# A change to a kernel

A Trainium2 kernel in Tile. Each change is traced through the code before it is run; then its result is given, and at the end why.

## The inputs

From the reference program:

~~~python
D_MODEL = 1024
BATCH = 1
SEQ = 512
DEPTH = 1
NSA_HEADS = 8
NSA_KV_GROUPS = 2
NSA_REP = NSA_HEADS // NSA_KV_GROUPS
NSA_HEAD_DIM = 64
CMP_LEN = 32
CMP_STRIDE = 16
SLC_LEN = 64
SLC_TOPK = 8
WIN_LEN = 512
Q_BLK = 128
SEL_Q_BLK = 64
FORCE_SCORE = 1.0e4
NEG = -1.0e30
GDN_HEADS = 4
GDN_HEAD_DIM = 128
GDN_CONV = 4
GDN_CHUNK = 64
FFN_DIM = 2816
FFN_CONV = 3
DEEPNORM_ALPHA = (2.0 * DEPTH) ** 0.25
DEEPNORM_BETA = (8.0 * DEPTH) ** -0.25
LN_EPS = 1e-5
RMS_EPS = 1e-6
NSA_Q_W = NSA_HEADS * NSA_HEAD_DIM
NSA_KV_W = NSA_KV_GROUPS * NSA_HEAD_DIM
GDN_W = GDN_HEADS * GDN_HEAD_DIM
IN_WIDTHS = (NSA_Q_W, NSA_KV_W, NSA_KV_W, NSA_KV_W, NSA_KV_W, NSA_KV_W, NSA_KV_W,
             3 * NSA_HEADS, 3 * GDN_W, GDN_HEADS, GDN_HEADS, GDN_W, 2 * D_MODEL)
IN_WIDTH = sum(IN_WIDTHS)
kernel_name = "nsa_gdn_gated_hybrid_deepnorm"
~~~

The reference program's inputs, by name, type and shape:

~~~text
x: float32 [1, 512, 1024]
w_in: float32 [1, 1024, 5408]
nsa_cmp_pos: float32 [1, 2, 32, 64]
nsa_cmp_w1: float32 [1, 2, 2048, 64]
nsa_cmp_w2: float32 [1, 2, 64, 64]
w_nsa_out: float32 [1, 512, 1024]
gdn_conv_w: float32 [1, 4, 1536]
gdn_a_log: float32 [1, 4]
gdn_dt_bias: float32 [1, 4]
gdn_norm_w: float32 [1, 128]
w_gdn_out: float32 [1, 512, 1024]
w_o: float32 [1, 1024, 1024]
ln1_g: float32 [1, 1024]
ln1_b: float32 [1, 1024]
ffn_w_up: float32 [1, 1024, 5632]
ffn_conv_w: float32 [1, 3, 5632]
ffn_w_down: float32 [1, 2816, 1024]
ln2_g: float32 [1, 1024]
ln2_b: float32 [1, 1024]
~~~

## The kernel

This version passes the check below. Parts that the changes do not touch are left out, as marked.

~~~python
import itertools
import math
from contextlib import ExitStack
import numpy as np
import concourse.bass as bass
import concourse.tile as tile
from concourse import mybir
from concourse._compat import with_exitstack
F32 = mybir.dt.float32
F32R = mybir.dt.float32r
AF = mybir.ActivationFunctionType
OP = mybir.AluOpType
AX = mybir.AxisListType
PSUM = bass.MemoryType.PSUM
S = 512
D = 1024
KD = 8
# ... lines 18 to 20 left out
NF = 22
NP = NF // 2
# ... lines 23 to 61 left out
def layout(a):
# ... lines 63 to 65 left out
    units = lambda w: w.reshape(w.shape[0] // 128, 128, w.shape[1] // 128, 128).transpose(2, 1, 0, 3)
    w_in = g("w_in")[0]
    widths = (512, 128, 128, 128, 128, 128, 128, 24, 1536, 4, 4, 512, 2048)
    at = np.cumsum((0,) + widths)
    col = [w_in[:, at[i]:at[i + 1]] for i in range(13)]
    q, ck, cv, sk, sv, wk, wv, ng, qkv, be, de, gg, mg = col
    tiles = []
    for h in range(4):
        for i in (1, 0, 2):
            tiles.append(qkv[:, i * 512 + h * 128:i * 512 + (h + 1) * 128])
        tiles.append(gg[:, h * 128:(h + 1) * 128])
    tiles += [ck, cv]
    for i in (slice(0, 64), slice(64, 128)):
        tiles.append(np.concatenate([sk[:, i], wk[:, i]], axis=1))
# ... lines 80 to 85 left out
    up = units(g("ffn_w_up")[0]).reshape(2, NF, 128, 8, 128).transpose(1, 2, 0, 3, 4)
    w1 = g("nsa_cmp_w1")[0].reshape(2, 16, 2, 64, 64).transpose(2, 3, 1, 0, 4).reshape(128, 16, 2, 64)
    w2 = g("nsa_cmp_w2")[0]
    pos = g("nsa_cmp_pos")[0].reshape(2, 16, 2, 64).transpose(2, 3, 0, 1).reshape(128, 2, 16)
    ch = lambda w, n: w.reshape(w.shape[0], n, 128).transpose(2, 1, 0)
    gcw = ch(g("gdn_conv_w")[0], 12).reshape(128, 3, 4, 4)
    d = {
# ... lines 93 to 98 left out
        "w2": np.concatenate([np.concatenate([w2[0], w2[0]], axis=1),
                              np.concatenate([w2[1], w2[1]], axis=1)], axis=0),
        "pos": pos,
        "tiny": np.concatenate([gcw.reshape(128, 48), np.broadcast_to(g("gdn_a_log").reshape(1, 4), (128, 4)),
                                np.broadcast_to(g("gdn_dt_bias").reshape(1, 4), (128, 4)),
                                g("gdn_norm_w")[0].reshape(128, 1)], axis=1),
        "wm": wm.reshape(8, 128, 8, 128),
        "wo": g("w_o")[0].reshape(4, 2, 128, 2, 512).transpose(1, 2, 3, 0, 4),
        "up": up,
        "fcw": ch(g("ffn_conv_w")[0], 44),
        "down": g("ffn_w_down")[0].reshape(NF // 2, 2, 128, 2, 512).transpose(3, 0, 2, 1, 4),
        "lnr": np.stack([g("ln1_g")[0], g("ln1_b")[0], g("ln2_g")[0], g("ln2_b")[0]]),
    }
    return {k: np.ascontiguousarray(v) for k, v in d.items()}
LAG = 1
PRE = 150
LATE = 2500
SHIFT = {'q0': -145, 'a0': -3160, 'b0': -2897, 'a1': -1567, 'b1': -1214, 'a2': -669, 'q3': -440, 'j3': -2154, 'a4': -1760, 'g2': 2211, 'o2': -4563, 'i1': -138, 'b5': -1422, 'y2': 402, 'q1': -8014, 'g1': -1551, 'y3': 8737, 'y1': 59, 'b3': -1705, 'k0': 2, 'm2': -8060, 'g3': 1693, 'b6': 0, 'v2': -39, 'j1': -105, 'm0': -4343, 'b7': -399, 'o3': 198, 'y0': 69, 'q2': 1367, 'g4': -13060, 'm3': -869, 'v0': 51, 'j0': -3953, 'v1': 20, 'o1': -5670, 'v3': 718, 'o0': -2311, 'n2': -8069, 'g0': -2749, 'b2': 104, 'k1': -1999, 'j2': 125, 'p0': 153, 'a3': -126, 'm1': -2337, 'n3': -71, 'n1': -1122, 'i0': -1387, 'a5': -724, 'p1': -116, 'i2': -116, 'i3': 286, 'n0': -13, 'a6': -114, 'g5': 541, 'b4': 688, 'a7': 1553, 'w2': 6, 'w3': 139, 'w1': -1280, 'w0': 197, 'c': -18}
# ... lines 117 to 122 stand in the diff
def body(ctx: ExitStack, tc: tile.TileContext, d, out):
    nc = tc.nc
    V, A, G, PE = nc.vector, nc.scalar, nc.gpsimd, nc.tensor
    def E(name, h, d="V"):
        return {"V": V, "G": G, "A": A}[ENGINE.get(f"{name}{h}", d)]
    def bc(ap, shape):
        return ap.to_broadcast(shape)
    class Rows:
        def __init__(self, st, name, bufs, **kw):
            self.small = st.enter_context(tc.tile_pool(name=name + "_s", bufs=bufs, **kw))
            st.callback(self.fill)
            self.big = st.enter_context(tc.tile_pool(name=name, bufs=bufs, **kw))
            self.bufs, self.used = bufs, {}
        def tile(self, shape, dt, name, tag=None, bufs=None):
            kw = {"name": name}
            if tag is not None:
                kw["tag"] = tag
            if bufs is not None:
                kw["bufs"] = bufs
            n = 4 * math.prod(shape[1:])
            if n % 256 == 0:
                return self.big.tile(list(shape), dt, **kw)
            n, m = -(-n // 32) * 32, bufs or self.bufs
            self.used[tag or name] = max(n * m, self.used.get(tag or name, 0))
            return self.small.tile(list(shape), dt, **kw)
        def fill(self):
            left = -sum(self.used.values()) % 256
            if left:
                self.small.tile([128, left // 4], F32, name="rest")
    psum = lambda name, bufs: ctx.enter_context(tc.tile_pool(name=name, bufs=bufs, space=PSUM))
    for side, n in (("left", 128), ("right", 224)):
        edge = ctx.enter_context(tc.tile_pool(name="edge_" + side, bufs=1, side=side))
        edge.tile([128, n // 4], F32, name="edge_" + side)
    cp = Rows(ctx, "consts", 1)
    wp = ctx.enter_context(tc.tile_pool(name="stream", bufs=2))
    early = ExitStack()
    pool = lambda st, **kw: st.enter_context(tc.tile_pool(**kw))
    xp = pool(early, name="xp", bufs=1, side="left")
    ph1 = ExitStack()
    nsa = Rows(ph1, "nsa", 1, side="right")
    sp = Rows(ph1, "slots", 1, side="right")
    def slot(tag, name, shape=(128, 512), dt=F32):
        return sp.tile(list(shape), dt, name=name, tag=tag, bufs=BUFS[tag])
    ps1 = ExitStack()
    pg = ps1.enter_context(tc.tile_pool(name="pg", bufs=BUFS["pg"], space=PSUM))
    ps0 = ExitStack()
    pb = ps0.enter_context(tc.tile_pool(name="pb", bufs=1, space=PSUM))
    gps = lambda shape=(128, 512): pg.tile(list(shape), F32, name="gps")
    dps = lambda shape=(128, 512): pd.tile(list(shape), F32, name="dps")
    aps = lambda shape=(128, 512): pa.tile(list(shape), F32, name="aps")
    xh = xp.tile([128, KD, S], F32R, name="xh")
    xl = xp.tile([128, KD, S], F32R, name="xl")
    ess = ExitStack()
    es = pool(ess, name="es", bufs=1, side="left")
    def load_all():
        xr = [es.tile([128, S], F32, name=f"xr{k}") for k in range(KD)]
        raw = [es.tile([128, 2, 288], F32, name=f"wB{k}") for k in range(KD // 2)]
        for k in range(KD):
            n = 2 if k < 2 else 1
            for i in range(n):
                ts = slice(i * S // n, (i + 1) * S // n)
                nc.sync.dma_start(out=xr[k][:, ts], in_=d["xT"][:, k, ts])
                if i == 0 and k < 2:
                    nc.sync.dma_start(out=raw[0][:, k], in_=d["wB"][:, k, :])
                elif i == 0 and k % 2 == 0:
                    nc.sync.dma_start(out=raw[k // 2], in_=d["wB"][:, k:k + 2, :])
        return xr, [r[:, i] for r in raw for i in range(2)]
    def split_block(k, xr, raw):
        wh = wp.tile([128, 288], F32R, name="wh", bufs=BUFS["wh"])
        wl = wp.tile([128, 288], F32R, name="wl", bufs=BUFS["wl"])
        n = 2 if k < 2 else 1
        for i in range(n):
            ts = slice(i * S // n, (i + 1) * S // n)
            A.activation(xh[:, k, ts], xr[:, ts], AF.Copy)
            if i == 0:
                if k == 0:
                    V.tensor_copy(wh, raw)
                else:
                    A.activation(wh, raw, AF.Copy)
                V.tensor_tensor(wl, raw, wh.bitcast(F32), op=OP.subtract)
            V.tensor_tensor(xl[:, k, ts], xr[:, ts], xh[:, k, ts].bitcast(F32), op=OP.subtract)
        return wh, wl
    def split_w(src, shape, eng, first=A):
        raw = wp.tile(shape, F32, name="raw", bufs=BUFS["raw"])
        nc.sync.dma_start(out=raw, in_=src)
        half = shape[1] // 2
        hi, lo = [], []
        for i in range(2):
            r = raw[:, i * half:(i + 1) * half]
            wh = wp.tile([128, half] + list(shape[2:]), F32R, name="wh", bufs=BUFS["wh"])
            if first is A:
                A.activation(wh, r, AF.Copy)
            else:
                first.tensor_copy(wh, r)
            wl = wp.tile([128, half] + list(shape[2:]), F32R, name="wl", bufs=BUFS["wl"])
            eng.tensor_tensor(wl, r, wh.bitcast(F32), op=OP.subtract)
            hi += [wh[:, k] for k in range(half)]
            lo += [wl[:, k] for k in range(half)]
        return hi, lo
    def product(ps, w, m, n):
        (wh, wl), (mh_, ml_) = w, m
        first = None
        for k in range(n):
            i = PE.matmul(ps, wh[k], mh_(k), start=(k == 0), stop=False)
            first = first or i
            PE.matmul(ps, wh[k], ml_(k), start=False, stop=False)
            PE.matmul(ps, wl[k], mh_(k), start=False, stop=(k == n - 1))
        return first
    HOLD = {}
    dr = ctx.enter_context(tc.tile_pool(name="sums", bufs=1, space=bass.MemoryType.DRAM))
    wsum = [dr.tile([128, NP, S], F32, name=f"wsum{i}") for i in range(4)]
    osum = [dr.tile([128, TT, S], F32, name=f"osum{i}") for i in range(4)]
    FIRST = {}
    def sums_o():
        o = d["wo"]
        todo = [(0, o[0, :, 0], 0), (1, o[0, :, 1], 0), (0, o[0, :, 1], 1), (1, o[1, :, 1], 1), (2, osum[1], 0), (2, o[0, :, 0], 1),
# ... lines 239 to 244 stand in the diff
        return d["down"][c, :, :, r, :].rearrange("j p c -> p j c")
    def sums(n, after):
        todo = [[(0, w_block(0, 0), 0), (1, w_block(0, 1), 0)], [(0, w_block(0, 1), 1)], [(1, w_block(1, 1), 1)],
                [(2, wsum[1], 0)], [(2, w_block(0, 0), 1)], [(3, wsum[2], 0)], [(3, w_block(1, 0), 1)]][n]
        for to, src, add in todo:
            i = G.dma_start(out=wsum[to], in_=src, **({"accum_op": OP.add} if add else {}))
            tc.add_manual_dep(i.ins, after.ins.name, mybir.DependencyInfo(
                mybir.DependencyClass.NoSync, mybir.DependencyReason.SCHED_ONLY), reason="its predecessor has landed")
    def gemm_t(u, eng=None, after=None):
        w = split_w(d["wT"][u], [128, KD, 128], E("ws", u, "G"), E("wh", u, "A"))
        ps = gps()
        FIRST[u] = first = product(ps, w, (lambda k: xh[:, k, :], lambda k: xl[:, k, :]), KD)
        if after is not None:
            tc.add_manual_dep(first.ins, after.ins.name, mybir.DependencyInfo(
                mybir.DependencyClass.NoSync, mybir.DependencyReason.SCHED_ONLY), reason="its rows have no room before")
        return ps
    def rsqrt(o, i, n):
        G.tensor_tensor(o, i, minus_half[:, :n], op=OP.pow)
# ... lines 263 to 265 left out
    def token_major():
        pss = [pb.tile([128, 288], F32, name=f"pb{t}") for t in range(TT)]
        xr, raw = load_all()
        for k in range(KD):
            wh, wl = split_block(k, xr[k], raw[k])
            for t in range(TT):
                ts = slice(t * 128, (t + 1) * 128)
                PE.matmul(pss[t], xh[:, k, ts], wh, start=(k == 0), stop=False)
                PE.matmul(pss[t], xh[:, k, ts], wl, start=False, stop=False)
                PE.matmul(pss[t], xl[:, k, ts], wh, start=False, stop=(k == KD - 1))
        for t in range(TT):
            ps = pss[t]
            hi = vcat[:, t, :, :, 0, :]
            src = ps[:, :256].rearrange("p (a b c) -> p a b c", a=2, b=2)
            A.activation(hi, src, AF.Copy)
            V.tensor_tensor(vcat[:, t, :, :, 1, :], src, hi.bitcast(F32), op=OP.subtract)
            A.activation(gsig[:, t, :], ps[:, 256:280], AF.Tanh, scale=0.5)
            A.activation(bd[:, t, :], ps[:, 280:288], AF.Copy)
        V.tensor_scalar(gsig, gsig, 0.5, 0.5, op0=OP.mult, op1=OP.add)
# ... lines 285 to 288 left out
    for i in range(8):
        PE.matmul(idle[:, :128], still, still, start=True, stop=True)
    token_major()
    ps0.close()
    ess.close()
# ... lines 294 to 296 left out
    fcw = cp.tile([128, 2 * NF, 3], F32, name="fcw")
# ... lines 298 to 306 left out
    with tc.high_priority(offset=-PRE):
        V.tensor_copy(upper_r, C["upper"])
        G.tensor_copy(same_r, C["same"])
        V.tensor_scalar(gnw, gnw, 0.5, None, op0=OP.mult)
    minus_half = cp.tile([128, 8], F32, name="minus_half")
    V.memset(minus_half, -0.5)
    with tc.high_priority(offset=-LATE):
        nc.sync.dma_start(out=fcw, in_=d["fcw"])
        V.tensor_scalar(fcw[:, NF:, :], fcw[:, NF:, :], 0.5, None, op0=OP.mult)
# ... lines 316 to 322 left out
    def decays():
        sm = lambda name: nsa.tile([128, TT, GH], F32, name=name)
        tb = sm("tb")
        A.activation(tb, bd[:, :, 0:4], AF.Tanh, scale=0.5)
        V.tensor_scalar(hbeta, tb, 0.25, 0.25, op0=OP.mult, op1=OP.add)
        V.tensor_scalar(beta, tb, 0.5, 0.5, op0=OP.mult, op1=OP.add)
# ... lines 329 to 333 left out
        A.activation(e, ay, AF.Exp, scale=-1.0)
        z = sm("sz")
        V.tensor_scalar(z, e, 2.0, None, op0=OP.add)
        V.reciprocal(z, z)
        V.tensor_tensor(z, z, e, op=OP.mult)
        z2 = sm("sz2")
        V.tensor_tensor(z2, z, z, op=OP.mult)
        acc = sm("sacc")
# ... lines 342 to 345 left out
        V.tensor_tensor(acc, acc, z, op=OP.mult)
        V.scalar_tensor_tensor(acc, y, 0.0, acc, op0=OP.max, op1=OP.add)
# ... lines 348 to 351 left out
        V.tensor_tensor(gdl, gdec, gdh.bitcast(F32), op=OP.subtract)
        ps = dps()
# ... lines 354 to 360 left out
    def conv_silu(ps, w, o, key, h):
        acc = slot("in", "acc")
        A.activation(acc, ps, AF.Copy, scale=w[:, 3:4])
# ... lines 364 to 373 left out
        A.activation(th, acc, AF.Tanh, scale=0.5)
# ... lines 375 to 430 left out
    def gdn_mid(h):
# ... lines 432 to 439 left out
        PE.matmul(pe, upper_r, grh, start=True, stop=False)
        PE.matmul(pe, upper_r, grl, start=False, stop=True)
# ... lines 442 to 450 left out
        at = st["at"] = slot("st", "at", c4)
        for c2 in range(2):
# ... lines 453 to 456 left out
            cs = slice(c2 * 2, c2 * 2 + 2)
# ... lines 458 to 461 left out
    def gdn_tri(h):
        st = HS[h]
        m = st["m"]
        lo = slot("mid", "lo", c4)
        E("lo", h).tensor_tensor(lo, m, bc(C["low"][:, None, :], c4), op=OP.mult)
# ... lines 467 to 471 left out
        for r0, n in ((8, 16), (0, 8)):
            rs = slice(r0, r0 + 8)
            sh = (128, TT, 8, n)
            pl = dps(sh)
# ... lines 476 to 481 left out
        xs = sp.tile([128, TT, 16], F32, name="xs", bufs=2)
        E("xs", h).tensor_copy(xs, bc(C["row"][:, None, :], (128, TT, 16)))
# ... lines 484 to 491 left out
    def gdn_inv(h):
        st = HS[h]
        m, z = st["m"], st["z"]
        px = dps(c4)
# ... lines 496 to 498 left out
        half = lambda t: t.rearrange("p c (b two j) -> p c b two j", two=2, j=16)[:, :, :, 1, :]
        py = dps((128, TT, 64))
# ... lines 501 to 504 left out
        pz = dps((128, TT, 64))
# ... lines 506 to 510 left out
        px = dps(c4)
# ... lines 512 to 515 left out
        py = dps((128, TT, 32))
# ... lines 517 to 520 left out
        A.activation(ym[f2[0]], py[f2[0]], AF.Copy, scale=-1.0)
        V.tensor_scalar(ym[f2[1]], py[f2[1]], -1.0, None, op0=OP.mult)
        pz = dps((128, TT, 32))
# ... lines 524 to 528 left out
        px = dps((64, TT, 64))
# ... lines 530 to 534 left out
        py = dps((64, TT, 64))
# ... lines 536 to 538 left out
        A.activation(ym, py, AF.Copy, scale=-1.0)
        pz = dps((64, TT, 64))
# ... lines 541 to 543 left out
    def gdn_out(h):
        st = HS[h]
        kq, kd, vb, at, z, gk = (st[k] for k in ("kq", "kd", "vb", "at", "z", "gk"))
# ... lines 547 to 581 left out
    def gdn_gate(h):
# ... lines 583 to 586 left out
        A.activation(gt, pgt, AF.Tanh, scale=0.5)
        gs = slot("out", "gs")
        V.scalar_tensor_tensor(gs, gt, 1.0, pgt, op0=OP.add, op1=OP.mult)
# ... lines 590 to 596 left out
        V.tensor_tensor(t, cq, cq, op=OP.mult)
        V.scalar_tensor_tensor(t, t, 1.0 / 128, so[:, 0], op0=OP.mult, op1=OP.mult)
        V.tensor_scalar(t, t, RMS_EPS, None, op0=OP.add)
        rsqrt(t, t, TT)
        V.tensor_tensor(t, t, cq, op=OP.mult)
        y = slot("out", "y", c4)
        rowscale(E("y", h), y, ot, so[:, 2, :, None])
        py = dps(c4)
# ... lines 605 to 609 left out
        ps = gemm_t(18 + g, after=HOLD.get("k") if g else None)
# ... lines 611 to 622 left out
        ps = gemm_t(20 + pr, after=HOLD.get(2 * pr - 3))
# ... lines 624 to 636 left out
    def compressed():
# ... lines 638 to 640 left out
        w2 = ct.tile([128, 128], F32, name="w2")
# ... lines 642 to 654 left out
        for i in range(2):
            w1.append(wp.tile([128, 8, 128], F32, name="raw", bufs=BUFS["raw"]))
            nc.sync.dma_start(out=w1[i], in_=d["w1"][:, 8 * i:8 * i + 8].rearrange("p a b c -> p a (b c)"))
        ph = aps()
# ... lines 659 to 668 left out
        V.tensor_tensor(t, u, u, op=OP.mult)
        V.tensor_scalar(t, t, 0.044715, 1.0, op0=OP.mult, op1=OP.add)
        V.tensor_tensor(t, t, u, op=OP.mult)
        A.activation(t, t, AF.Tanh, scale=GELU_C)
        V.scalar_tensor_tensor(u, t, 1.0, u, op0=OP.add, op1=OP.mult)
# ... lines 674 to 693 left out
    def cmp_attn(g):
        sh = (128, TT, 4, 32)
        ps = aps(sh)
# ... lines 697 to 704 left out
        V.tensor_reduce(mx, s, axis=AX.X, op=OP.max)
# ... lines 706 to 709 left out
        V.tensor_reduce(sm, s, axis=AX.X, op=OP.add)
# ... lines 711 to 716 left out
        hi = nsa.tile([128, S], F32R, name="pch")
        lo = nsa.tile([128, S], F32R, name="pcl")
        pf = pt.rearrange("p a b -> p (a b)")
        A.activation(hi, pf, AF.Copy)
        V.tensor_tensor(lo, pf, hi.bitcast(F32), op=OP.subtract)
# ... lines 722 to 726 left out
    UNITS = [((0, 0), (1, 0)), ((0, 1), (1, 1)), ((0, 2),), ((0, 3),), ((1, 2),), ((1, 3),)]
    POUT = {}
    def scores(h, u):
        g = h // 4
        slope = 2.0 ** -(h + 1)
        parts = UNITS[u]
        w = 512 // len(parts)
        ps = aps((128, len(parts), w))
# ... lines 735 to 738 left out
        brs, ts = slice(br, br + len(parts)), slice(t * 128, n)
        PE.matmul(ps[:, :, :n], Q2[h][:, ts], KK[g][0][:, brs, :n], start=True, stop=False)
        HOLD["k"] = HOLD[h] = PE.matmul(ps[:, :, :n], Q2[h][:, ts], KK[g][1][:, brs, :n], start=False, stop=True)
        for i, (br, t) in enumerate(parts):
            n = (t + 1) * 128
            V.tensor_tensor_reduce(out=s[:, i, :n], in0=ps[:, i, :n], in1=C["alibi"][:, 512 - n:], scale=-slope,
                                   scalar=3.0e38, op0=OP.add, op1=OP.min, accum_out=mn[:, 0, i:i + 1])
            A.activation(s[:, i, :n], s[:, i, :n], AF.Exp, scale=-1.0, bias=mn[:, 0, i:i + 1],
                         accum_out=mn[:, 1, i:i + 1])
        V.reciprocal(mn[:, 2, :], mn[:, 1, :])
        for i, (br, t) in enumerate(parts):
            n = (t + 1) * 128
            e = E(f"p{u}", h)
            sc = gsig[:, t, (br + 1) * 8 + h:(br + 1) * 8 + h + 1]
            if e is A:
                V.tensor_tensor(mn[:, 2, i:i + 1], mn[:, 2, i:i + 1], sc, op=OP.mult)
                A.activation(s[:, i, :n], s[:, i, :n], AF.Copy, scale=mn[:, 2, i:i + 1])
# ... lines 756 to 758 left out
    def flip(h, u, s):
        g = h // 4
        if h % 4 == 0 and u == 0:
            for j in range(4):
                rs = slice(32 * j, 32 * j + 32)
                G.tensor_copy(vm[rs, j], vcb[rs, g].rearrange("p a b -> p (a b)").bitcast(F32))
        parts = UNITS[u]
        br, t = parts[0]
        n = t + 1
        pt = aps((128, len(parts), n, 128))
        for i in range(len(parts)):
            for k in range(n):
                PE.transpose(pt[:, i, k, :], s[:, i, k * 128:(k + 1) * 128], ident)
        own = (slice(br, br + len(parts)), slice(t, 4 * t + 1, 3))
        th, tl = pth[:, own[0], own[1], :], ptl[:, own[0], own[1], :]
        A.activation(th, pt, AF.Copy)
        V.tensor_tensor(tl, pt, th.bitcast(F32), op=OP.subtract)
# ... lines 776 to 780 left out
        for k in range(4):
            c = min(k, 2)
            w = vcat[:, k, br, g].rearrange("p a b -> p (a b)")
            for i, src in enumerate((pth, ptl)):
                PE.matmul(pout[:, 128 * c:], w, src[:, br, 3 * k + c:3 * k + 4, :],
# ... lines 786 to 789 left out
        for i in range(2):
            PE.matmul(pout, vm[:, j], PC[g][i], start=False, stop=(i == 1))
# ... lines 792 to 799 left out
    def attn(h, us):
        for u in us:
# ... lines 802 to 804 left out
            late.append((h, u, s))
# ... lines 806 to 809 left out
    def merge(i, pl):
        ps = gemm_t(24 + i)
        t = pl.tile([128, S], F32, name="mt", bufs=BUFS["mg" if pl is mgp else "mr"])
        A.activation(t, ps, AF.Tanh, scale=0.5)
        MG[i] = t
    pd = ps1.enter_context(tc.tile_pool(name="pd", bufs=BUFS["pd"], space=PSUM))
    pa = ps1.enter_context(tc.tile_pool(name="pa", bufs=BUFS["pa"], space=PSUM))
    po = ps1.enter_context(tc.tile_pool(name="po", bufs=1, space=PSUM))
    decays()
    yo = mgp = None
    at = 0
    for step in ORDER:
        f = {"c": compressed, "k": keys, "q": queries, "p": cmp_attn, "a": lambda h: attn(h, (0, 1, 2)), "b": lambda h: attn(h, (3, 4, 5)),
             "i": gdn_k, "j": gdn_q, "v": gdn_v, "m": gdn_mid, "n": gdn_tri, "w": gdn_inv, "y": gdn_gate,
             "o": gdn_out, "g": lambda i: merge(i, mgp)}[step[0]]
        with tc.high_priority(offset=-(at + SHIFT.get(step, 0))):
            p0 = tc.tile_snap_priority()
            f(*[int(i) for i in step[1:]])
            at += tc.tile_snap_priority() - p0
        if step == "c":
# ... lines 830 to 835 stand in the diff
    ps1.close()
    mix = ExitStack()
    mx = pool(mix, name="mx", bufs=1, side="right")
    mh = mx.tile([128, KD, S], F32R, name="mh")
    ml = mx.tile([128, KD, S], F32R, name="ml")
    wos = ExitStack()
    wop = pool(wos, name="wop", bufs=1, side="right")
    mid = ExitStack()
    mg2 = pool(mid, name="mg2", bufs=1, side="right")
    yoh = mg2.tile([128, 2 * GH, S], F32R, name="yoh")
    ps2 = ExitStack()
    pm = ps2.enter_context(tc.tile_pool(name="pm", bufs=2, space=PSUM))
    pg = ps2.enter_context(tc.tile_pool(name="pg2", bufs=2, space=PSUM))
    gps = lambda shape=(128, 512): pg.tile(list(shape), F32, name="gps")
    ah = wop.tile([128, 3, TT, 256], F32R, name="ah")
    al = wop.tile([128, 3, TT, 256], F32R, name="al")
    ob = []
    def o_load():
        n = len(ob)
        src = [d["wo"][0, :, 0], d["wo"][1, :, 0], osum[0], osum[2], d["wo"][1, :, 1], osum[1], osum[3]][n // 2]
        raw = wp.tile([128, 2, S], F32, name="raw", bufs=BUFS["raw"])
        nc.sync.dma_start(out=raw, in_=src[:, n % 2 * 2:n % 2 * 2 + 2, :])
        hi = wop.tile([128, 2, S], F32R, name="woh", bufs=BUFS["wo"])
        lo = wop.tile([128, 2, S], F32R, name="wol", bufs=BUFS["wo"])
        A.activation(hi, raw, AF.Copy)
        V.tensor_tensor(lo, raw, hi.bitcast(F32), op=OP.subtract)
        ob.append((hi, lo))
    def split(hi, lo, x):
        A.activation(hi, x, AF.Copy)
        V.tensor_tensor(lo, x, hi.bitcast(F32), op=OP.subtract)
    yol = []
    for i in range(8):
        src = (oT + yT)[i]
        A.activation(yoh[:, i, :], src, AF.Copy)
        yol.append(yo_tile("yol", F32R))
        V.tensor_tensor(yol[i], src, yoh[:, i, :].bitcast(F32), op=OP.subtract)
    done = BUFS["mg"]
    for m in range(8):
        while done < min(16, max(2 * m + 4, BUFS["mg"] + 2)):
            merge(done, mg2)
            done += 1
        wh, wl = split_w(d["wm"][m], [128, KD, 128], V)
        t = []
        for b in range(2):
            ps = pm.tile([128, S], F32, name=f"pm{b}")
            product(ps, (wh[4 * b:], wl[4 * b:]), (lambda k: yoh[:, 4 * b + k, :], lambda k: yol[4 * b + k]), 4)
            v = MG.pop(2 * m + b)
            V.scalar_tensor_tensor(v, v, 1.0, ps, op0=OP.add, op1=OP.mult)
            t.append(v)
        V.tensor_tensor(t[0], t[0], t[1], op=OP.add)
        j = m // 2
        if m % 2 == 0:
            even = t[0]
            split(mh[:, m, :256], ml[:, m, :256], even[:, :256])
            s = wop.tile([128, 256], F32, name="as", bufs=2)
            V.tensor_tensor(s, even[:, :256], even[:, 256:], op=OP.subtract)
            split(mh[:, m, 256:], ml[:, m, 256:], s)
        else:
            odd = t[0]
            split(mh[:, m, :], ml[:, m, :], odd)
            s0, s1, s3 = even[:, 256:], even[:, :256], odd[:, :256]
            V.tensor_tensor(s0, s0, odd[:, 256:], op=OP.subtract)
            split(ah[:, 0, j], al[:, 0, j], s0)
            V.tensor_tensor(s1, s0, s1, op=OP.subtract)
# ... lines 900 to 902 left out
        if 1 <= m <= BUFS["wo"]:
            o_load()
    mid.close()
    early.close()
    ps2.close()
    ln = Rows(ctx, "ln", 1, side="left")
    x1 = ln.tile([128, TT, D], F32, name="x1")
    wxs = ExitStack()
    wx = pool(wxs, name="wx", bufs=1, side="left")
# ... lines 912 to 917 left out
    def layer_norm(r, gb, st, after=lambda i: None, halves=(0, 1)):
# ... lines 919 to 926 left out
        for i in halves:
            cs = slice(i * 512, (i + 1) * 512)
# ... lines 929 to 935 left out
    def x1_parts(t, i):
        ts = slice(t * 128, (t + 1) * 128)
        pt = pt3.tile([128, 4, 128], F32, name="pt")
        for j in range(4):
            PE.transpose(pt[:, j, :], x1[:, t, (4 * i + j) * 128:(4 * i + j + 1) * 128], ident)
        hi, lo = mh[:, 4 * i:4 * i + 4, ts], ml[:, 4 * i:4 * i + 4, ts]
        A.activation(hi, pt, AF.Copy)
        V.tensor_tensor(lo, pt, hi.bitcast(F32), op=OP.subtract)
# ... lines 944 to 946 left out
    for t in range(TT):
        nc.sync.dma_start(out=x1[:, t, :], in_=d["x"][t * 128:(t + 1) * 128, :])
        A.activation(x1[:, t, :], x1[:, t, :], AF.Copy, scale=ALPHA)
    st1 = [ln.tile([128, 2, 6], F32, name=f"sa{t}") for t in range(TT)]
    def o_product(a, ps, fresh, n):
        for j in range(TT):
# ... lines 953 to 955 left out
            for t in range(2):
                ts = slice(t * 128, t * 128 + 128)
                for i, (x, y) in enumerate(((0, 0), (0, 1), (1, 0))):
                    PE.matmul(ps[t], a[x](j)[:, ts], w[y][:, j % 2, :], start=fresh and j == 0 and i == 0,
                              stop=j == TT - 1 and i == 2, skip_group_check=True)
    def o_add(t, i, ps, f, done=False):
        r = x1[:, t, i * 512:(i + 1) * 512]
        V.scalar_tensor_tensor(r, ps, f, r, op0=OP.mult, op1=OP.add)
        if done:
            V.bn_stats(out=st1[t][:, i, :], in_=r)
    def pure_o(m, cs):
        return (lambda j: mh[:, 2 * j + m, cs]), (lambda j: ml[:, 2 * j + m, cs])
    def sum_o(s):
        return (lambda j: ah[:, s, j]), (lambda j: al[:, s, j])
    lo_, hi_ = slice(0, 256), slice(256, 512)
# ... lines 971 to 998 left out
    wos.close()
    NE = 2
    fws = ExitStack()
    fw = pool(fws, name="fw", bufs=1, side="left")
    first = {}
    for p in range(NE):
        for b in range(2):
            raw = wp.tile([128, KD, 128], F32, name="raw", bufs=BUFS["raw"])
            nc.sync.dma_start(out=raw, in_=d["up"][p, :, b])
            wh = fw.tile([128, KD, 128], F32R, name=f"wh{p}{b}")
            wl = fw.tile([128, KD, 128], F32R, name=f"wl{p}{b}")
            A.activation(wh, raw, AF.Copy)
            V.tensor_tensor(wl, raw, wh.bitcast(F32), op=OP.subtract)
            first[p, b] = (wh, wl, pu.tile([128, S], F32, name=f"pu{b}"))
    for half in range(2):
        hs = slice(half * 256, half * 256 + 256)
        for n, (wh, wl, ps) in enumerate(first.values()):
            if half == 0 and n == 2:
                x1_both(2)
            if half == 0 and n == 3:
                x1_both(3)
            product(ps[:, hs], ([wh[:, k] for k in range(KD)], [wl[:, k] for k in range(KD)]),
                    (lambda k: mh[:, k, hs], lambda k: ml[:, k, hs]), KD)
    fws.close()
# ... lines 1023 to 1034 stand in the diff
        raw = wp.tile([128, 2, S], F32, name="raw", bufs=BUFS["raw"])
        nc.sync.dma_start(out=raw[:, :len(js)], in_=src[:, js[0]:js[0] + len(js), :])
        r = []
        for i, j in enumerate(js):
# ... lines 1039 to 1046 stand in the diff
            A.activation(hi, raw[:, i], AF.Copy)
# ... lines 1048 to 1074 stand in the diff
        G.tensor_tensor(th, th, g[1], op=OP.mult)
# ... lines 1076 to 1092 stand in the diff
    ln2 = tw.tile([128, 2, D], F32, name="ln2")
    rows_of(ln2, 2)
# ... lines 1095 to 1118 stand in the diff
    GROUPS = [[0]] + [[j, j + 1] for j in range(1, NP, 2)]
    def go(a, src, ps, fresh, ahead=None, then=None):
        for g, js in enumerate(GROUPS):
            if ahead is not None and 1 <= g <= 3:
                sum_parts(ahead, g - 1, last)
            if then is not None and 1 <= g <= 4:
                then(g - 1)
            ws = soon.pop() if soon else block(src, js)
            pairs = [(j, w, t) for j, w in zip(js, ws) for t in range(2)]
            if then is not None and g == len(GROUPS) - 1:
                pairs.sort(key=lambda x: x[2])
            for j, w, t in pairs:
                last = three(ps[t], a, j, t, w, fresh and j == 0, j == NP - 1)
    def take(t, cs, ps, op):
        r = x1[:, t, cs]
        V.scalar_tensor_tensor(r, r, ALPHA, ps, op0=OP.mult, op1=op)
    def more(t, cs, ps, op):
        r = x1[:, t, cs]
        V.tensor_tensor(r, r, ps, op=op)
    stats = [ln.tile([128, 2, 6], F32, name=f"st{t}") for t in range(TT)]
    def count(t, i):
        V.bn_stats(out=stats[t][:, i, :], in_=x1[:, t, i * 512:(i + 1) * 512])
    def norm(t, halves=(0, 1)):
        ts = slice(t * 128, (t + 1) * 128)
        r = x1[:, t, :]
        layer_norm(r, ln2, stats[t], lambda j: nc.sync.dma_start(
            out=out[ts, j * 512:(j + 1) * 512], in_=r[:, j * 512:(j + 1) * 512]), halves)
# ... lines 1146 to 1148 left out
    px, pz = bank("px"), bank("pz")
    go(pure(0), b11, px, True)
    for t in range(2):
        take(t, left, px[t], OP.add)
    py = [pu.tile([128, S], F32, name=f"pu{t}") for t in range(2)]
    go(pure(1), b21, py, True, ahead=0)
    for t in range(2):
        more(t, left, py[t], OP.add)
        count(t, 0)
    go(summed(0), wsum[0], pz, True, ahead=1)
    for t in range(2):
        take(2 + t, right, pz[t], OP.add)
    go(summed(1), wsum[2], px, False, ahead=3)
    for t in range(2):
        take(t, right, px[t], OP.subtract)
    go(summed(3), b22, pz, False, ahead=2)
    for t in range(2):
        more(t, right, pz[t], OP.add)
        count(t, 1)
    go(summed(2), wsum[1], px, False, then=half_norm)
    for t in range(2):
        more(2 + t, right, px[t], OP.subtract)
# ... lines 1171 to 1181 stand in the diff
        held += zip((j, j + 1), block(wsum[3], [j, j + 1], hold))
    for t in range(2):
        for j, w in held:
            three(px[t], a, j, t, w, False, j == NP - 1)
        take(2 + t, left, px[t], OP.add)
        count(2 + t, 0)
        norm(2 + t)
_INS = ["consts", "xT", "x", "wT", "wB", "w1", "w2", "pos", "tiny", "wm", "wo", "up",
        "fcw", "down", "lnr"]
def program(arrays):
    import concourse.bacc as bacc
    nc = bacc.Bacc("TRN2", target_bir_lowering=False, num_devices=1, dynamic_dma_scratch_size=4096)
    d = {k: nc.dram_tensor(f"in_{k}", arrays[k].shape, F32, kind="ExternalInput").ap() for k in _INS}
    out = nc.dram_tensor("out_0_dram", (S, D), F32, kind="ExternalOutput").ap()
# ... lines 1196 to 1204 left out
~~~

## The check

Each version is built for the chip and then run in the instruction-level simulator with its race detector on. The run must end, and the outputs must be finite and agree with the reference within bounds. A version can fail by a data race, a semaphore race, a deadlock, NaN or inf, wrong values, a read of memory that it has not written, or a refusal by the build. The simulator fills memory that was never written with NaN and refuses most reads of bytes that still belong to an earlier tile. Tile gives a tile its slot at its first write; tiles of one tag take their slots in the order in which the code first writes them, while other ready work may be reordered; a deadlock over slots is found when the kernel is built. The race detector takes semaphore waits and drains, with what follows from them, as order. Queue order serves between TensorE's matmuls and transposes, except in the row-tile case below; on another engine it does not order a compute instruction's write after an earlier compute instruction's read, whatever the distance. It also counts as data races, when nothing orders them, two engines on one PSUM bank and 32-partition quadrant, reads included; two matmuls from different row tiles of one tiling mode into one bank and quadrant; and two Pool instructions in which different Q7 cores both read or both write the same 16 partitions, the cores being counted from each operand's start partition. A wait on an engine's compute instruction covers its earlier compute instructions. Most reads of SBUF or PSUM bytes last written under another tensor's name are refused, padding included.

## Change 1, to the kernel above

~~~diff
--- before.py
+++ after.py
@@ -117,6 +117,10 @@
 ENGINE = {'p36': 'V', 'p15': 'V', 'p44': 'A', 'p52': 'A', 'vb0': 'A', 'p03': 'A', 'p24': 'G', 'p14': 'A', 'p40': 'V', 'kd2': 'A', 'p45': 'A', 'kd0': 'V', 'p26': 'V', 'vb1': 'A', 'lo3': 'G', 'p04': 'A', 'p05': 'V', 'p54': 'G', 'p56': 'A', 'kd1': 'A', 'kd3': 'A', 'sq1': 'V', 'xs3': 'G', 'vb2': 'A', 'wh31': 'V', 'ws4': 'V', 'ws11': 'V', 'ws29': 'V', 'p23': 'V', 'wh2': 'A', 'wh43': 'V', 'p57': 'A', 'ws43': 'V', 'wh42': 'V', 'ws30': 'V', 'wh8': 'V', 'ws14': 'G', 'wh32': 'G', 'wh35': 'G', 'ws15': 'V', 'sq3': 'V', 'y1': 'V', 'z3': 'V', 'wh0': 'A', 'wh36': 'G', 'wh38': 'G', 'wh1': 'G', 'ws1': 'V', 'ws18': 'V', 'ws38': 'G', 'p46': 'V', 'wh39': 'V', 'sv2': 'V', 'sk0': 'G', 'p53': 'V', 'ws16': 'V', 'ws36': 'V', 'ws40': 'V', 'ws5': 'V', 'p07': 'A', 'xs2': 'G', 'ck2': 'V', 'wh34': 'G', 'ws21': 'G', 'wh46': 'G', 'ws42': 'V', 'wh47': 'G', 'ws32': 'G', 'wh44': 'A', 'ws34': 'G', 'ws39': 'V', 'lo0': 'G', 'gx80': 'V', 'gx81': 'G', 'gx82': 'G', 'gx83': 'V', 'xs1': 'V', 'ws27': 'G', 'sv0': 'G', 'ws0': 'V', 'wh5': 'V', 'wh22': 'G', 'ws9': 'V', 'wh6': 'A', 'wh17': 'A', 'cv1': 'V', 'wh37': 'V', 'ws25': 'G', 'ws17': 'V', 'ws20': 'V', 'wh14': 'V', 'wh30': 'A', 'cv2': 'G', 'wh33': 'G', 'ws28': 'V', 'cv21': 'V', 'ws35': 'V', 'wh24': 'V', 'ck0': 'G', 'y2': 'A', 'p06': 'A', 'ck1': 'G', 'ck30': 'G', 'p27': 'A', 'p16': 'A', 'y3': 'G', 'z2': 'G', 'ws13': 'G', 'ws12': 'V', 'ws31': 'V', 'p17': 'A', 'gx160': 'G', 'wh13': 'G', 'p37': 'G', 'wh4': 'V', 'ws19': 'V', 'sk3': 'G', 'wh21': 'G', 'wh28': 'A', 'wh15': 'A', 'ws37': 'G', 'p42': 'A', 'ws33': 'G', 'wh16': 'A', 'ws24': 'V', 'ck31': 'V', 'vb3': 'V', 'xs0': 'V', 'wh3': 'A', 'ws10': 'V', 'wh12': 'A', 'ws23': 'V', 'p25': 'A', 'wh11': 'V', 'ws26': 'V', 'wh25': 'A', 'wh26': 'V', 'cq32': 'V', 'p43': 'A', 'cv11': 'V', 'wh23': 'A', 'p13': 'G', 'wh10': 'A', 'wh18': 'V', 'wh7': 'A', 'wh20': 'V', 'cq31': 'V', 'cq22': 'G', 'p10': 'A', 'p35': 'A', 'p12': 'A', 'p11': 'V', 'wh19': 'V', 'p41': 'G', 'lo2': 'V', 'cv12': 'V', 'ck10': 'V', 'cq0': 'V', 'p20': 'A', 'wh9': 'A', 'p00': 'V', 'ck32': 'V', 'p34': 'V', 'ws45': 'G', 'sk2': 'V', 'ws8': 'V', 'cv31': 'V', 'ck20': 'V', 'ck12': 'V', 'sq0': 'V', 'ws46': 'V', 'p51': 'A', 'cv10': 'V', 'wh41': 'V', 'p47': 'G', 'ws3': 'G', 'cq30': 'V', 'p50': 'V', 'gx163': 'V', 'p21': 'G', 'ck21': 'V', 'gx161': 'V', 'wh40': 'A', 'z1': 'V', 'cv20': 'V', 'sv1': 'V', 'gy161': 'V', 'lo1': 'G', 'cq21': 'G', 'gy162': 'V', 'ws22': 'G', 'gy160': 'G', 'ws41': 'V', 'ws7': 'G', 'gy82': 'V', 'cv22': 'V', 'wh45': 'V', 'sk1': 'V', 'cq10': 'G', 'ws6': 'G', 'p32': 'V', 'p30': 'V', 'wh29': 'V', 'gy80': 'G', 'z0': 'G', 'sq2': 'V', 'wh27': 'G', 'ws47': 'G', 'sv3': 'V', 'cv0': 'G', 'p01': 'V', 'cv32': 'V', 'cq11': 'V', 'cq1': 'V', 'gy83': 'V', 'p22': 'V', 'gy81': 'V', 'p33': 'V', 'ws2': 'G', 'ck22': 'V', 'cq20': 'V', 'y0': 'V', 'ws44': 'V'}
 ORDER = "q0 k0 i0 q1 j0 c m0 n0 w0 i1 j1 v0 p0 v1 o0 a0 y0 b0 a1 m1 b1 a2 n1 w1 b2 i2 j2 o1 y1 m2 n2 a3 v2 w2 q2 o2 q3 y2 g0 b3 k1 p1 i3 j3 m3 g1 a4 n3 b4 a5 g2 v3 w3 g3 b5 a6 b6 g4 a7 o3 b7 y3 g5".split()
 SUMS = [4, 5, 2, 3, 8, 9, 10, 22]
+SUMS_U = [23, 11, 24, 12, 13, 25, 14, 27]
+U_AT = [1, 2, 0, 3]
+SEVEN = [5, 7, 9, 11, 13, 15, 17]
+NA = 9
 ROUNDS = [2, 4, 6, 8, 10, 13, 15]
 BUFS = {"wo": 5, "w2": 2, 'in': 3, 'st': 6, 'mid': 3, 'out': 5, 'att': 3, 'ob': 1, 'qf': 2, 'kq': 2, 'lx': 1, 'pg': 2, 'pd': 2, 'pa': 3, 'raw': 3, 'wh': 3, 'wl': 3, 'q2': 4, 'mg': 6, 'mr': 3}
 @with_exitstack
@@ -239,6 +243,18 @@
                 (3, osum[2], 0), (3, o[1, :, 0], 1)]
         for (to, src, add), u in zip(todo, SUMS):
             i = G.dma_start(out=osum[to], in_=src, **({"accum_op": OP.add} if add else {}))
+            tc.add_manual_dep(i.ins, FIRST[u].ins.name, mybir.DependencyInfo(
+                mybir.DependencyClass.NoSync, mybir.DependencyReason.SCHED_ONLY), reason="its predecessor has landed")
+    usum = dr.tile([128, len(SEVEN), 4, 4 * 128], F32, name="usum")
+    def u_block(r, c):
+        a, n = SEVEN[0], len(SEVEN)
+        return d["up"][a:a + 2 * n:2, :, c, 4 * r:4 * r + 4, :].rearrange("u p k f -> p u (k f)")
+    def sums_u():
+        at = lambda i: usum[:, :, U_AT[i], :]
+        todo = [(0, u_block(0, 0), 0), (1, u_block(0, 1), 0), (0, u_block(0, 1), 1), (1, u_block(1, 1), 1),
+                (2, at(1), 0), (2, u_block(0, 0), 1), (3, at(2), 0), (3, u_block(1, 0), 1)]
+        for (to, src, add), u in zip(todo, SUMS_U):
+            i = G.dma_start(out=at(to), in_=src, **({"accum_op": OP.add} if add else {}))
             tc.add_manual_dep(i.ins, FIRST[u].ins.name, mybir.DependencyInfo(
                 mybir.DependencyClass.NoSync, mybir.DependencyReason.SCHED_ONLY), reason="its predecessor has landed")
     def w_block(r, c):
@@ -830,6 +846,7 @@
             yo = pool(early, name="yo", bufs=1, side="left")
             mgp = pool(early, name="mg", bufs=1, side="left")
     sums_o()
+    sums_u()
     tail = ExitStack()
     tail.enter_context(tc.high_priority(offset=-100000))
     ph1.close()
@@ -1023,12 +1040,58 @@
     wxs.close()
     ps3.close()
     fp = ctx.enter_context(tc.tile_pool(name="ffn", bufs=1, side="left"))
-    ph = fp.tile([128, 3, NP, 256], F32R, name="ph")
-    pl = fp.tile([128, 3, NP, 256], F32R, name="pl")
-    sr = [fp.tile([128, NP, 256], F32, name=f"sr{i}", tag=f"sr{i}") for i in range(4)]
+    class Parts:
+        def __init__(self, name, shape, dt, src=(), **kw):
+            self.name, self.shape, self.dt, self.kw = name, shape, dt, kw
+            self.t = [self.part(src[0], "a", NA)]
+            if len(src) > 1:
+                self.rest(src[1])
+        def rest(self, pool_):
+            self.t.append(self.part(pool_, "b", NP - NA))
+        def part(self, pool_, x, n):
+            kw = {"bufs": self.kw["bufs"]} if "bufs" in self.kw else {}
+            return pool_.tile([128] + self.shape + [n, 256], self.dt, name=self.name + x,
+                              tag=self.kw.get("tag", self.name) + x, **kw)
+        def js(self, a, b, i=None):
+            t, o = (self.t[0], 0) if b <= NA else (self.t[1], NA)
+            return t[:, a - o:b - o] if i is None else t[:, i, a - o:b - o]
+        def j(self, j, i=None):
+            r = self.js(j, j + 1, i)
+            return r[:, 0] if not isinstance(i, slice) else r[:, :, 0]
+    ph = Parts("ph", [3], F32R, (fp,))
+    pl = Parts("pl", [3], F32R, (fp,))
+    sr = [Parts(f"sr{i}", [], F32, (fp,)) for i in range(4)]
     fss = ExitStack()
     fs = pool(fss, name="fs", bufs=1, side="right")
     pdn = psum("pdn", 1)
+    sxs = ExitStack()
+    sx = pool(sxs, name="sx", bufs=1, side="left")
+    xs_ = [tuple(sx.tile([128, 4, 256], F32R, name=f"s{x}{i}") for x in "hl") for i in range(4)]
+    def x_sum(i, terms, last=None):
+        raw = wp.tile([128, 4, 256], F32, name="raw", bufs=BUFS["raw"])
+        n = 0
+        for f, (k, cs) in terms:
+            for y in (mh, ml):
+                src = y[:, 4 * k:4 * k + 4, cs].bitcast(F32)
+                e = E(f"xs{i}", n)
+                if last is None and n == 0:
+                    first_ = src
+                elif last is None and n == 1:
+                    e.tensor_tensor(raw, first_, src, op=OP.add)
+                else:
+                    a = raw if n > (0 if last is not None else 1) else last
+                    e.tensor_tensor(raw, a, src, op=OP.add if f > 0 else OP.subtract)
+                n += 1
+        hi, lo = xs_[i]
+        A.activation(hi, raw, AF.Copy)
+        E("xl", i).tensor_tensor(lo, raw, hi.bitcast(F32), op=OP.subtract)
+        return raw
+    x11, x12, x21, x22 = ((k, slice(256 * r, 256 * r + 256)) for r in range(2) for k in range(2))
+    def x_sums():
+        s = x_sum(0, [(1, x21), (-1, x22)])
+        s = x_sum(1, [(-1, x11)], s)
+        x_sum(3, [(1, x12)], s)
+        x_sum(2, [(1, x11), (-1, x21)])
     soon = []
     turn = itertools.cycle(range(5))
     def block(src, js, hold=None):
@@ -1039,8 +1102,8 @@
             if hold is not None:
                 hi, lo = hold(j)
             elif next(turn) > 2:
-                hi = fp.tile([128, S], F32R, name="wh2", bufs=BUFS["w2"])
-                lo = fp.tile([128, S], F32R, name="wl2", bufs=BUFS["w2"])
+                hi = fq.tile([128, S], F32R, name="wh2", bufs=BUFS["w2"])
+                lo = fq.tile([128, S], F32R, name="wl2", bufs=BUFS["w2"])
             else:
                 hi = wp.tile([128, 1, S], F32R, name="wh", bufs=BUFS["wh"])[:, 0]
                 lo = wp.tile([128, 1, S], F32R, name="wl", bufs=BUFS["wl"])[:, 0]
@@ -1048,27 +1111,124 @@
             V.tensor_tensor(lo, raw[:, i], hi.bitcast(F32), op=OP.subtract)
             r.append((hi, lo))
         return r
+    def seven(p):
+        n = SEVEN.index(p)
+        px = pdn.tile([128, S], F32, name=f"px{n % 2}")
+        py = pdn.tile([128, S], F32, name="pz0")
+        pz = pdn.tile([128, S], F32, name="pz1")
+        f = [fs.tile([128, S], F32, name=f"wf{b}", bufs=1) for b in range(2)]
+        left_, right_ = slice(0, 256), slice(256, 512)
+        raws, cut = {}, {}
+        def weights(i):
+            if i % 2 == 0:
+                raws[i] = raw = wp.tile([128, 2, 512], F32, name="raw", bufs=BUFS["raw"])
+                flat = lambda c, a, b: d["up"][p, :, c, a:b, :].rearrange("p (a k) f -> p a (k f)", k=4)
+                if i == 0:
+                    nc.sync.dma_start(out=raw, in_=flat(0, 0, 8))
+                elif i == 2:
+                    nc.sync.dma_start(out=raw, in_=usum[:, n, 0:2, :])
+                elif i == 4:
+                    nc.sync.dma_start(out=raw[:, 0:1], in_=usum[:, n, 2:3, :])
+                    nc.sync.dma_start(out=raw[:, 1:2], in_=flat(1, 4, 8))
+                else:
+                    nc.sync.dma_start(out=raw[:, 0:1], in_=usum[:, n, 3:4, :])
+            r = raws[i - i % 2][:, i % 2]
+            hi = wp.tile([128, 512], F32R, name="wh", bufs=BUFS["wh"])
+            lo = wp.tile([128, 512], F32R, name="wl", bufs=BUFS["wl"])
+            E("uh", 10 * p + i, "A").activation(hi, r, AF.Copy)
+            E("ul", 10 * p + i).tensor_tensor(lo, r, hi.bitcast(F32), op=OP.subtract)
+            return hi, lo
+        def mul(i, ps, a, fresh):
+            hi, lo = weights(i)
+            m = None
+            for k in range(4):
+                ks = slice(128 * k, 128 * k + 128)
+                for w, x in ((hi, a[0]), (hi, a[1]), (lo, a[0])):
+                    q = PE.matmul(ps[:, :256], w[:, ks], x(k), start=fresh and k == 0 and m in (None, q0),
+                                  stop=k == 3 and w is lo) if False else PE.matmul(
+                        ps[:, :256], w[:, ks], x(k), start=fresh and m is None, stop=k == 3 and w is lo,
+                        skip_group_check=True)
+                    m = m or q
+            return m
+        pure_ = lambda v: tuple((lambda k, y=y: y[:, 4 * v[0] + k, v[1]]) for y in (mh, ml))
+        sum_ = lambda i: tuple((lambda k, y=y: y[:, k]) for y in xs_[i])
+        mul(0, px, pure_(x11), True)
+        A.activation(f[0][:, left_], px[:, :256], AF.Copy)
+        yield
+        mul(1, py, pure_(x12), True)
+        V.tensor_tensor(f[0][:, left_], f[0][:, left_], py[:, :256], op=OP.add)
+        mul(2, px, sum_(1), False)
+        A.activation(f[1][:, left_], px[:, :256], AF.Copy, scale=-1.0)
+        yield
+        mul(3, pz, sum_(0), True)
+        A.activation(f[1][:, right_], pz[:, :256], AF.Copy)
+        mul(4, px, sum_(2), False)
+        V.tensor_tensor(f[1][:, right_], f[1][:, right_], px[:, :256], op=OP.subtract)
+        yield
+        mul(5, pz, sum_(3), False)
+        V.tensor_tensor(f[1][:, left_], f[1][:, left_], pz[:, :256], op=OP.add)
+        mul(6, px, pure_(x22), False)
+        A.activation(f[0][:, right_], px[:, :256], AF.Copy)
+        yield f
+    def gated(p, b, ps):
+        w = fcw[:, b * NF + p, :]
+        acc = fs.tile([128, S], F32, name=f"fa{b}", bufs=2)
+        A.activation(acc, ps, AF.Copy, scale=w[:, 2:3])
+        for i in (1, 0):
+            n = 2 - i
+            V.scalar_tensor_tensor(acc[:, n:], ps[:, :S - n], w[:, i:i + 1], acc[:, n:],
+                                   op0=OP.mult, op1=OP.add)
+        return acc
+    raws_ = {}
+    def plain(p, b, half, ps):
+        if half == 0:
+            raws_[b] = wp.tile([128, KD, 128], F32, name="raw", bufs=BUFS["raw"])
+            nc.sync.dma_start(out=raws_[b], in_=d["up"][p, :, b])
+        r = raws_[b][:, 4 * half:4 * half + 4]
+        hi = wp.tile([128, 4, 128], F32R, name="wh", bufs=BUFS["wh"])
+        lo = wp.tile([128, 4, 128], F32R, name="wl", bufs=BUFS["wl"])
+        A.activation(hi, r, AF.Copy)
+        V.tensor_tensor(lo, r, hi.bitcast(F32), op=OP.subtract)
+        m = None
+        for j in range(4):
+            k = 4 * half + j
+            for i, (w, x) in enumerate(((hi, mh), (hi, ml), (lo, mh))):
+                q = PE.matmul(ps, w[:, j], x[:, k, :], start=k == 0 and i == 0, stop=k == KD - 1 and i == 2,
+                              skip_group_check=True)
+                m = m or q
+        return m if half == 0 else None
+    ahead = None
     for p in range(NF):
+        if p == SEVEN[-1] + 1:
+            sxs.close()
+            fq = ctx.enter_context(tc.tile_pool(name="ffn2", bufs=1, side="left"))
+            for x in [ph, pl] + sr:
+                x.rest(fq)
+        if p == NE:
+            x_sums()
         g = []
+        if p in SEVEN:
+            f = next(ahead)
+            g = [gated(p, b, f[b]) for b in range(2)]
+        elif p + 1 in SEVEN:
+            ahead = seven(p + 1)
         for b in range(2):
+            if p in SEVEN:
+                continue
             if p < NE:
                 ps = first[p, b][2]
             else:
-                wu = split_w(d["up"][p, :, b], [128, KD, 128], V)
                 ps = pu.tile([128, S], F32, name=f"pu{b}")
-                i = product(ps, wu, (lambda k: mh[:, k, :], lambda k: ml[:, k, :]), KD)
+                i = None
+                for half in range(2):
+                    if p + 1 in SEVEN and (b or half):
+                        next(ahead)
+                    i = plain(p, b, half, ps) or i
                 if b == 0 and p in ROUNDS:
                     sums(ROUNDS.index(p), i)
             if b == 1 and p == NF - 1:
                 soon.append(block(w_block(0, 0), [0]))
-            w = fcw[:, b * NF + p, :]
-            acc = fs.tile([128, S], F32, name=f"fa{b}", bufs=2)
-            A.activation(acc, ps, AF.Copy, scale=w[:, 2:3])
-            for i in (1, 0):
-                n = 2 - i
-                V.scalar_tensor_tensor(acc[:, n:], ps[:, :S - n], w[:, i:i + 1], acc[:, n:],
-                                       op0=OP.mult, op1=OP.add)
-            g.append(acc)
+            g.append(gated(p, b, ps))
         th = fs.tile([128, S], F32, name="fth", bufs=3)
         A.activation(th, g[0], AF.Tanh, scale=0.5)
         V.scalar_tensor_tensor(th, th, 1.0, g[0], op0=OP.add, op1=OP.mult)
@@ -1076,17 +1236,18 @@
         j = p // 2
         t1, t2 = th[:, :256], th[:, 256:]
         if p % 2 == 0:
-            A.activation(ph[:, 0, j], t1, AF.Copy)
-            V.tensor_tensor(pl[:, 0, j], t1, ph[:, 0, j].bitcast(F32), op=OP.subtract)
-            V.tensor_tensor(sr[2][:, j], t1, t2, op=OP.subtract)
+            A.activation(ph.j(j, 0), t1, AF.Copy)
+            V.tensor_tensor(pl.j(j, 0), t1, ph.j(j, 0).bitcast(F32), op=OP.subtract)
+            V.tensor_tensor(sr[2].j(j), t1, t2, op=OP.subtract)
             a11, a21 = t1, t2
         else:
             both = th.rearrange("p (a c) -> p a c", a=2)
-            A.activation(ph[:, 1:3, j], both, AF.Copy)
-            V.tensor_tensor(pl[:, 1:3, j], both, ph[:, 1:3, j].bitcast(F32), op=OP.subtract)
-            V.tensor_tensor(sr[0][:, j], a21, t2, op=OP.subtract)
-            V.tensor_tensor(sr[1][:, j], sr[0][:, j], a11, op=OP.subtract)
-            V.tensor_tensor(sr[3][:, j], sr[1][:, j], t1, op=OP.add)
+            bs = slice(1, 3)
+            A.activation(ph.j(j, bs), both, AF.Copy)
+            V.tensor_tensor(pl.j(j, bs), both, ph.j(j, bs).bitcast(F32), op=OP.subtract)
+            V.tensor_tensor(sr[0].j(j), a21, t2, op=OP.subtract)
+            V.tensor_tensor(sr[1].j(j), sr[0].j(j), a11, op=OP.subtract)
+            V.tensor_tensor(sr[3].j(j), sr[1].j(j), t1, op=OP.add)
     fss.close()
     mix.close()
     tw = ctx.enter_context(tc.tile_pool(name="tw", bufs=1, side="right"))
@@ -1095,24 +1256,24 @@
     parts, TAG = {}, {0: "sl", 1: "sr0", 3: "sr1", 2: "sr3"}
     def sum_parts(s, n, after):
         if n == 0:
-            lo = (fp if parts else tw).tile([128, NP, 256], F32R, name=f"sl{s}", tag=TAG[s])
-            parts[s] = tw.tile([128, NP, 256], F32R, name="hs", tag="hs", bufs=2), lo
-        js = slice(4 * n, min(4 * n + 4, NP))
-        hi, lo = (x[:, js] for x in parts[s])
-        for i in (A.activation(hi, sr[s][:, js], AF.Copy),
-                  V.tensor_tensor(lo, sr[s][:, js], hi.bitcast(F32), op=OP.subtract)):
+            parts[s] = (Parts(f"hs{s}", [], F32R, (tw, tw), tag="hs", bufs=2),
+                        Parts(f"sl{s}", [], F32R, (fp, fq) if parts else (tw, tw), tag=TAG[s]))
+        js = ((0, 5), (5, NA), (NA, NP))[n]
+        hi, lo = (x.js(*js) for x in parts[s])
+        for i in (A.activation(hi, sr[s].js(*js), AF.Copy),
+                  V.tensor_tensor(lo, sr[s].js(*js), hi.bitcast(F32), op=OP.subtract)):
             tc.add_manual_dep(i.ins, after.ins.name, mybir.DependencyInfo(
                 mybir.DependencyClass.NoSync, mybir.DependencyReason.SCHED_ONLY), reason="weight blocks go first")
     def three(ps, a, j, t, w, first, last):
         ts = slice(t * 128, t * 128 + 128)
         for i, (x, y) in enumerate(((0, 0), (0, 1), (1, 0))):
-            m = PE.matmul(ps, a[x][:, j, ts], w[y], start=first and i == 0, stop=last and i == 2,
+            m = PE.matmul(ps, a[x](j)[:, ts], w[y], start=first and i == 0, stop=last and i == 2,
                           skip_group_check=True)
         return m
     def pure(i):
-        return ph[:, i], pl[:, i]
+        return tuple((lambda j, x=x: x.j(j, i)) for x in (ph, pl))
     def summed(s):
-        return parts[s]
+        return tuple(x.j for x in parts[s])
     def bank(tag):
         return [pdn.tile([128, S], F32, name=f"{tag}{t}") for t in range(2)]
     left, right = slice(0, 512), slice(512, 1024)
@@ -1171,11 +1332,13 @@
     for t in range(2):
         count(2 + t, 1)
     NL = 10
-    big = [pl_.tile([128, 5, S], F32R, name=f"w4{i}", tag=t, **kw) for i, (pl_, t, kw) in enumerate(
-        ((tw, "sl", {}), (fp, "sr0", {}), (tw, "hs", {"bufs": 2}), (tw, "hs", {"bufs": 2})))]
+    big = [(tw if i != 1 else fq).tile([128, 4 if i % 2 == 2 else 5, S], F32R, name=f"w4{i}") for i in range(4)] if False else [
+        tw.tile([128, 4, S], F32R, name="w40", tag="sla"), fp.tile([128, 4, S], F32R, name="w41", tag="sr0a"),
+        tw.tile([128, 4, S], F32R, name="w42", tag="hsa", bufs=2), tw.tile([128, 4, S], F32R, name="w43", tag="hsa", bufs=2),
+        fq.tile([128, 2, S], F32R, name="w44"), fq.tile([128, 2, S], F32R, name="w45")]
     def hold(j):
         i = j - (NP - NL)
-        return big[2 * (i // 5)][:, i % 5], big[2 * (i // 5) + 1][:, i % 5]
+        return big[2 * (i // 4)][:, i % 4], big[2 * (i // 4) + 1][:, i % 4]
     a = pure(2)
     held = [(0, block(wsum[3], [0])[0])]
     for j in range(1, NP, 2):
~~~

### Trace

**Step 1. Inventory, in diff order.**
- Constants: `SUMS_U`, `U_AT`, `SEVEN = [5, 7, 9, 11, 13, 15, 17]` and `NA = 9` are new. `ROUNDS = [2, 4, 6, 8, 10, 13, 15]` is an unchanged context line.
- DRAM tile `usum` [128, 7, 4, 512], `u_block`, and `sums_u` with eight Pool DMAs, called after `sums_o()`.
- `Parts` splits `ph`, `pl` and `sr` along j into 9 + 2, the second part coming from a later pool `fq`.
- Pool `sx` holds four hi/lo pairs [128, 4, 256]. `x_sum`/`x_sums` fill them through tag `raw`.
- `block` takes `wh2`/`wl2` from `fq`.
- `seven(p)` is a generator on PSUM tags `px0`/`px1`, `pz0`, `pz1` and SBUF tags `wf0`, `wf1`. `gated` and `plain` are helpers.
- The loop over p closes `sx`, opens `fq`, drives the generator, and skips the plain body for p in `SEVEN`.
- Tail: `sum_parts`, `three`, `pure`, `summed`, `big` and `hold` are adapted to `Parts`.

**Step 2. Usum contents.** Logical sums are W0 = B11+B12, W1 = B12+B22, W2 = W1+B11, W3 = W2+B21. `U_AT=[1,2,0,3]` puts W2 in slot 0, W0 in slot 1, W1 in slot 2, W3 in slot 3. The slice `a:a + 2 * n:2` is 5:19:2, seven units, giving [128, 7, 512] on both sides. Every slot is written by a plain copy before its accumulate, and each pair overlaps in bytes, so Tile orders it by completion. The accumulate is issued from GpSimd, which the Trainium skill's page on DMA requires.

**Step 3. Is the seven-product algebra right?** `x11..x22` unpack as (k0,t0), (k1,t0), (k0,t1), (k1,t1). `x_sums` gives s0 = x21−x22, s1 = s0−x11, s3 = s1+x12, s2 = x11−x21.
- `mul(0)`: B11·x11 into px. f0 left = px, then adds B21·x12 from py: correct.
- `mul(2)`: px += W2·s1. f1 left = −px.
- `mul(3)`: pz = W0·s0. f1 right = pz.
- `mul(4)`: px += W1·s2. f1 right −= px, giving s0W0 − x11B11 − s1W2 − s2W1. Expanded this is x21B12 + x22B22: correct.
- `mul(5)`: pz += B22·s3, added to f1 left: correct.
- `mul(6)`: px += W3·x22. f0 right = px: correct.

The raw tiles match: i=2 loads slots 0 and 1, i=4 slot 2 with `flat(1, 4, 8)`, i=6 slot 3. The unwritten half of the last raw is not read.

**Step 4. PSUM flags.** px, py and pz are three tiles in three banks. Only the first matmul of a fresh product has `start`, which clears that bank's bits; the later ones accumulate. The partial reads are ScalarE and VectorE reads ordered by Tile. The branch naming `q0` sits under `if False` and is never evaluated.

**Step 5. Generator trips.** At p=4 the generator is made for 5. Its `next` runs at (b,half) = (0,1), (1,0), (1,1): three yields. At p=5 `f = next(ahead)` takes the fourth, which yields `f`. At p=16 and 17 the count is the same. At p=18, 19 is not in `SEVEN`. One generator ends before the next begins, so the single-slot tags `pz0` and `pz1` are not held crosswise.

**Step 6. Parts indexing.** j runs 0..10. p=17 has j=8, `js(8, 9)`, in part a. p=18 has j=9, and `rest(fq)` has run at `p == SEVEN[-1] + 1`. `sum_parts` ranges (0,5), (5,9), (9,11) never cross the split. `j(j, bs)` gives [128, 2, 256], matching `both`. In `hold`, i=0..9 uses pairs (0,1), (2,3), (4,5); i=8,9 index 0 and 1 of the two-wide `w44`/`w45`: in bounds.

**Step 7. Space.** Printed FFN pools: `fp` 92160, `fq` 36864, `fs` 18432 and `mx` 32768 make 180224. `stream` adds 24576 and `x1` 16384, for 221184. The constants are in part left out, so the total cannot be formed.

**Step 8. What goes missing when p in `SEVEN` skips the body?** The deciding lines are:
`if p in SEVEN:` / `continue`
followed, in the skipped part, by
`if b == 0 and p in ROUNDS:` / `sums(ROUNDS.index(p), i)`.
Trips:
- p=2, 4, 6, 8, 10: not in `SEVEN`, so rounds 0 to 4 are issued. They write wsum[0], wsum[1] and wsum[2].
- p=13: in `SEVEN`. Both b trips continue, so `sums(5, ...)` is never called.
- p=15: in `SEVEN`, so `sums(6, ...)` is never called.

Round 5 is `[(3, wsum[2], 0)]` and round 6 is `[(3, w_block(1, 0), 1)]`. These are the only two writes of `wsum[3]` in the `todo` list. Does another printed line call `sums`? The new `if p in SEVEN:` branch only does `next(ahead)` and `gated`, and `plain` and `seven` do not call it. Before the change, p=13 and 15 ran the plain body and issued both.

**Step 9. Is `wsum[3]` read?** Yes: `held = [(0, block(wsum[3], [0])[0])]` and `block(wsum[3], [j, j + 1], hold)`. `block` DMAs `src[:, js[0]:...]` into `raw`. Every j from 0 to 10 is read, and the products enter `take(2 + t, left, px[t], OP.add)`, hence the output rows. No write of any kind to this DRAM tile precedes the read, on any schedule.

**Step 10. Remaining places.** `SUMS_U` keys are units of `gemm_t`; 23 is a query and 24, 25, 27 are merges run by g0, g1 and g3, all in `ORDER`. The `sx` close and `fq` open reuse space under Tile's releases. No further fault shows in the printed lines.

**Step 11. Weighing.** The lost rounds 5 and 6 are certain, independent of scheduling, and leave `wsum[3]` without a writer. The first consequence expected is the load from `wsum[3]` reading never-written memory. NaN in the output would only follow from that read. A refusal by the build, over the writerless tile or over space, is the next possibility. The forecast is a failure by reading unwritten memory.

Verdict before the run: it reads memory that it has not written, or goes out of bounds (chance of passing: 4 in 100).

### Result

The version produced NaN or inf.

~~~text
NonfiniteError: wsum3_103 has 65536 nan elements, 100%
~~~

## Trying a fix

Step 8 found it, and step 9 the read: rounds 5 and 6, at p = 13 and 15, are skipped. `wsum3_103` is `wsum[3]`; its 65536 NaN elements, 100%, match the first load, `block(wsum[3], [0])`, of 128 × 512. Both rounds need a p outside `SEVEN`.

~~~diff
--- before.py
+++ after.py
@@ -122,5 +122,5 @@
 SEVEN = [5, 7, 9, 11, 13, 15, 17]
 NA = 9
-ROUNDS = [2, 4, 6, 8, 10, 13, 15]
+ROUNDS = [2, 4, 6, 8, 10, 14, 16]
 BUFS = {"wo": 5, "w2": 2, 'in': 3, 'st': 6, 'mid': 3, 'out': 5, 'att': 3, 'ob': 1, 'qf': 2, 'kq': 2, 'lx': 1, 'pg': 2, 'pd': 2, 'pa': 3, 'raw': 3, 'wh': 3, 'wl': 3, 'q2': 4, 'mg': 6, 'mr': 3}
 @with_exitstack
~~~

Units 14 and 16 run `plain`, whose first half returns the matmul that `sums` needs. Both are below `NF`, so the copy and then the accumulate fill `wsum[3]` before the tail loads it. No tile or pool size changes. The accumulate sits one unit later, still before the tail, and Tile orders it by its bytes. What remains is a wrong value or race that the NaN hid; the seven products and the `Parts` indexing recount correctly. Chance of passing: 88 in 100.

The patched version passed the check.

The patch cures the fault: the run confirms that, with the last two rounds moved to units 14 and 16, the outputs agree with the reference. It does not show what a chip does, as the patched version was not run on one. The change is kept whole; the copy and the accumulate are each tied to a matmul one unit later. The call of `sums` could instead be mended so that units in `SEVEN` reach it too.

## Why change 1 failed

The deciding rule comes from the code: a tensor that is read needs a writer, and `wsum[3]` had none. Before the change the same `ROUNDS` list was safe, since every unit from `NE` = 2 on ran the body that calls `sums`. A chip would be harmed too, because the product would use whatever those DRAM bytes hold (not run).

The trace in hindsight. Steps 8 and 9 decided it, and both hold. Step 11's unwritten read and the reported NaN are one event, though the result is entered as NaN or inf and not under the kind that the verdict named. Step 11 left open a refusal by the build, and step 7 a space total that rested on left-out lines; the failing version was built and ran as far as this load, so neither stopped the build. The patched version differs from the failing one only in `ROUNDS`, and it passes the check with the sums, the seven products and the split of j left as they were.

To carry over. When a change makes some loop trips skip a body with `continue`, check each side task keyed to a trip number, here `ROUNDS` against `SEVEN`, and confirm that every buffer those tasks fill still has a writer before its read.
